# A change to a kernel

A Trainium2 kernel in Tile. Each change is traced through the code before it is run; then its result is given, and at the end why.

## The inputs

From the reference program:

~~~python
D_MODEL = 2048
BATCH = 1
SEQ = 256
DEPTH = 2
HEAD_DIM = 128
N_RET_HEADS = D_MODEL // (2 * HEAD_DIM)
N_NA_HEADS = D_MODEL // (2 * HEAD_DIM)
N_DIFF_HEADS = D_MODEL // (2 * HEAD_DIM)
N_X_HEADS = 4
X_HEAD_DIM = 128
N_MEM = 256
GRID_W = 64
NA_WIN_ROWS = 8
NA_WIN_COLS = 16
RET_CHUNK = 128
ATTN_BLOCK = 128
FFN_HIDDEN = -((-8 * D_MODEL) // (3 * 256)) * 256
RMS_EPS = 1e-6
kernel_name = "hybrid_retention_na_diffattn_encoder"
~~~

The reference program's inputs, by name, type and shape:

~~~text
x: float32 [1, 256, 2048]
mem: float32 [1, 256, 2048]
norm_mix_g: float32 [2, 2048]
norm_xattn_g: float32 [2, 2048]
norm_mem_g: float32 [2, 2048]
norm_ffn_g: float32 [2, 2048]
w_in_ab: float32 [1, 2048, 7168]
ret_decay_fwd: float32 [1, 8]
ret_decay_bwd: float32 [1, 8]
ret_out_g: float32 [1, 128]
na_q_g: float32 [1, 128]
na_k_g: float32 [1, 128]
na_rpb: float32 [1, 8, 15, 31]
w_out_ab: float32 [1, 2048, 2048]
w_in_c: float32 [1, 2048, 6144]
diff_q_g: float32 [1, 128]
diff_k_g: float32 [1, 128]
lambda_q1: float32 [1, 128]
lambda_k1: float32 [1, 128]
lambda_q2: float32 [1, 128]
lambda_k2: float32 [1, 128]
diff_out_g: float32 [1, 256]
w_out_c: float32 [1, 2048, 2048]
w_xq: float32 [2, 2048, 512]
w_xkv: float32 [2, 2048, 1024]
w_xo: float32 [2, 512, 2048]
xq_g: float32 [2, 128]
xk_g: float32 [2, 128]
w_ffn_in: float32 [2, 2048, 11264]
w_ffn_out: float32 [2, 5632, 2048]
~~~

## The kernel

This version passes the check below.

~~~python
import math
from collections import deque
from contextlib import ExitStack
import concourse.bass as bass
import concourse.tile as tile
from concourse import mybir
from concourse._compat import with_exitstack
from concourse.masks import make_identity
F32 = mybir.dt.float32
F32R = mybir.dt.float32r
AF = mybir.ActivationFunctionType
ALU = mybir.AluOpType
AX = mybir.AxisListType
P = 128
D = 2048
T = 256
HD = 128
NB = 512
HID = 5632
EPS = 1e-6
SCALE = HD ** -0.5
LAM_INIT = 0.8 - 0.6 * math.exp(-0.3 * 1)
NEG = -1e30
LAND, MOVE = 2, 5
FFN_GROUPS = ((0, 4), (4, 8), (8, 11))
OPENING = {2: (2, 3), 4: (-1,), 6: (4, 5), 8: (-2,), 10: (6, 7), 12: (-3,), 14: (-4,)}
class Side:
    CAP = 5
    def __init__(self):
        self.tasks = []
        self.now = 0
        self.units = 0
    def add(self, gen, wait=0, cond=None):
        task = {"gen": gen, "at": self.now + wait, "cond": cond, "done": False, "on": False}
        self.tasks.append(task)
        return task
    def _step(self, task):
        task["on"] = True
        try:
            w = next(task["gen"])
            d, task["cond"] = w if isinstance(w, tuple) else (w, None)
            task["at"] = self.now + d
        except StopIteration:
            task["done"] = True
            self.tasks.remove(task)
    def _ready(self, task):
        started = task["on"] or sum(t["on"] for t in self.tasks) < self.CAP
        return started and (task["cond"] is None or task["cond"]())
    def pump(self, n=1):
        self.now += 1
        self.units += 1
        for _ in range(n):
            for task in self.tasks:
                if task["at"] <= self.now and self._ready(task):
                    self._step(task)
                    break
    def drain(self, targets):
        for target in list(targets):
            while not target["done"]:
                ready = [t for t in self.tasks[:self.tasks.index(target) + 1] if self._ready(t)]
                best = min(ready, key=lambda t: t["at"])
                self.now = max(self.now, best["at"])
                self._step(best)
@with_exitstack
def trunk_kernel(
    ctx: ExitStack,
    tc: tile.TileContext,
    x, mem, x_t, mem_t, gains,
    w_in_ab, dec_f, dec_b, rpb_rows, w_out_ab,
    w_in_c, lq1, lk1, lq2, lk2, w_out_c,
    w_xq, w_xkv, w_xo, w_ffn_in, w_ffn_out,
    out,
):
    nc = tc.nc
    def pool(name, bufs, **kw):
        return ctx.enter_context(tc.tile_pool(name=name, bufs=bufs, **kw))
    const = pool("const", 1)
    big = pool("big", 1)
    rawp = pool("rawp", 3)
    hip = pool("hip", 3)
    lop = pool("lop", 3)
    qk = pool("qk", 1)
    vp = pool("vp", 2)
    pp = pool("pp", 2)
    zp = pool("zp", 4)
    sqp = pool("sqp", 1)
    m8 = pool("m8", 1)
    att = pool("att", 7)
    sm = pool("sm", 4)
    dram = pool("dram", 4, space=bass.MemoryType.DRAM)
    ps_acc = pool("ps_acc", 2, space=bass.MemoryType.PSUM)
    ps_t = pool("ps_t", 2, space=bass.MemoryType.PSUM)
    ps_a = pool("ps_a", 2, space=bass.MemoryType.PSUM)
    x_sb = const.tile([P, 2, D], F32, name="x_sb")
    x_v = x[0].rearrange("(t p) d -> p t d", p=P)
    def load_x(b):
        nc.sync.dma_start(x_sb[:, :, b * NB:(b + 1) * NB], x_v[:, :, b * NB:(b + 1) * NB])
    gcol = const.tile([P, P + 11], F32, name="gcol")
    nc.scalar.dma_start(gcol, gains)
    xts = {}
    def load_xt(u):
        xts[u] = att.tile([P, 2, T], F32, tag="att", name="xt")
        nc.sync.dma_start(xts[u], x_t[:, 2 * u:2 * u + 2])
    load_xt(0)
    ident = const.tile([P, P], F32, name="ident")
    make_identity(nc, ident)
    mhalf = const.tile([P, 16], F32, name="mhalf")
    nc.gpsimd.memset(mhalf, -0.5)
    warm = const.tile([P, 1], F32, name="warm")
    nc.scalar.activation(warm, mhalf[:, 0:1], AF.Exp)
    tdiff = const.tile([P, 2, T], F32, name="tdiff")
    nc.gpsimd.iota(tdiff, pattern=[[-P, 2], [1, T]], base=0, channel_multiplier=-1,
                   allow_small_or_imprecise_dtypes=True)
    tabs = tdiff
    wmask = const.tile([P, 64], F32, name="wmask")
    nc.gpsimd.memset(wmask, 0.0)
    for q in range(2):
        lo_v, hi_v = wmask[64 * q:64 * q + 64, 0:48], wmask[64 * q:64 * q + 64, 16:64]
        nc.gpsimd.affine_select(lo_v, lo_v, pattern=[[1, 48]], compare_op=ALU.is_ge,
                                fill=NEG, base=8, channel_multiplier=-1)
        nc.gpsimd.affine_select(hi_v, hi_v, pattern=[[-1, 48]], compare_op=ALU.is_ge,
                                fill=NEG, base=7 - 16, channel_multiplier=1)
    lg = const.tile([P, 16], F32, name="lg")
    nlg = const.tile([P, 16], F32, name="nlg")
    lam = const.tile([P, 1], F32, name="lam")
    c_ret, c_naq, c_nak, c_dq, c_dk, c_do, c_xq, c_xk = 0, 1, 2, 3, 4, 5, 7, 9
    hcol = gcol[:, P:]
    def gain(i, layer, k):
        c = i * 32 + layer * 16 + k
        return gcol[:, c:c + 1]
    def head_gain(c):
        return hcol[:, c:c + 1]
    def params():
        for c, n, f in ((c_naq, 1, SCALE), (c_dq, 1, SCALE), (c_xq, 2, SCALE), (c_do, 2, 1.0 - LAM_INIT)):
            nc.vector.tensor_scalar(hcol[:, c:c + n], hcol[:, c:c + n], f, None, op0=ALU.mult)
        return
        yield
    def decays():
        dec = sm.tile([P, 16], F32, name="dec")
        nc.scalar.dma_start(dec[:, 0:8], dec_f.broadcast_to([P, 8]))
        nc.scalar.dma_start(dec[:, 8:16], dec_b.broadcast_to([P, 8]))
        e_t = sm.tile([P, 16], F32, name="e_t")
        z_t = sm.tile([P, 16], F32, name="z_t")
        z2 = sm.tile([P, 16], F32, name="z2")
        pl = sm.tile([P, 16], F32, name="pl")
        nc.vector.scalar_tensor_tensor(out=e_t, in0=dec, scalar=-1.0, in1=dec, op0=ALU.mult, op1=ALU.min)
        nc.scalar.activation(e_t, e_t, AF.Exp)
        nc.vector.tensor_scalar(z_t, e_t, 2.0, None, op0=ALU.add)
        nc.vector.reciprocal(z_t, z_t)
        nc.vector.tensor_mul(z_t, z_t, e_t)
        nc.vector.tensor_mul(z2, z_t, z_t)
        nc.vector.tensor_scalar(pl, z2, 2.0 / 17.0, 2.0 / 15.0, op0=ALU.mult, op1=ALU.add)
        for n in (13, 11, 9, 7, 5, 3, 1):
            nc.vector.tensor_mul(pl, pl, z2)
            nc.vector.tensor_scalar(pl, pl, 2.0 / n, None, op0=ALU.add)
        nc.vector.tensor_mul(pl, pl, z_t)
        nc.vector.tensor_scalar(nlg, dec, -1.0, 0.0, op0=ALU.mult, op1=ALU.max)
        nc.vector.tensor_add(nlg, nlg, pl)
        nc.vector.tensor_scalar(lg, nlg, -1.0, None, op0=ALU.mult)
        return
        yield
    def lambdas():
        lrow = att.tile([P, 4, HD], F32, tag="att", name="lrow")
        for i, l in enumerate((lq1, lk1, lq2, lk2)):
            nc.scalar.dma_start(lrow[:, i, :], l.broadcast_to([P, HD]))
        lprod = att.tile([P, 2, HD], F32, tag="att", name="lprod")
        lsum = sm.tile([P, 2], F32, name="lsum")
        lr = lrow.rearrange("p (a b) d -> p a b d", b=2)
        nc.vector.tensor_tensor(lprod, lr[:, :, 0, :], lr[:, :, 1, :], op=ALU.mult)
        nc.vector.tensor_reduce(lsum, lprod, axis=AX.X, op=ALU.add)
        nc.scalar.activation(lsum, lsum, AF.Exp)
        nc.vector.scalar_tensor_tensor(out=lam, in0=lsum[:, 1:2], scalar=-1.0, in1=lsum[:, 0:1],
                                       op0=ALU.mult, op1=ALU.add)
        nc.vector.tensor_scalar(lam, lam, LAM_INIT, None, op0=ALU.add)
        return
        yield
    def pair(which, name):
        hi = big.tile([P, 16, T], F32R, tag=f"{which}h", name=f"{name}h")
        lo = big.tile([P, 16, T], F32R, tag=f"{which}l", name=f"{name}l")
        return hi, lo
    side = Side()
    K4 = (0, 512, 1024, 1536)
    KT4 = (0, 4, 8, 12)
    LOOK = 2
    def woven(nblocks, nu, early, lead=2):
        head = [(b, u) for b in range(lead) for u in range(early)]
        head += [(b, u) for b in range(lead) for u in range(early, nu)]
        return head + [(b, u) for b in range(lead, nblocks) for u in range(nu)]
    def by_rows(nblocks, lead):
        head = [(b, 2 * c + u) for c in range(4) for b in range(lead) for u in range(2)]
        return head + [(b, u) for b in range(lead, nblocks) for u in range(8)]
    plan = []
    def phase(w2, rows, cols, order=None):
        nu = 2 * len(rows)
        plan.append((w2, rows, cols, order or [(b, u) for b in range(len(cols)) for u in range(nu)]))
    four = tuple(b * NB for b in range(4))
    cols_ab = [c + gi * NB for gi in range(2) for c in (4096, 5120, 6144)]
    cols_ab += [c + gi * NB for gi in range(2) for c in (0, 1024, 2048)] + [3072, 3072 + NB]
    cols_c = [c + b * NB for b in range(4) for c in (0, 2048, 4096)]
    start = [(b, 2 * c + u) for c in range(4) for b in range(2) for u in range(2)]
    start += [(b, u) for b in range(2, len(cols_ab)) for u in range(8)]
    for layer in range(2):
        j = layer // 2
        if layer % 2 == 0:
            phase(w_in_ab[j], K4, cols_ab, start)
            phase(w_out_ab[j], (1024, 1536, 0, 512), four, woven(4, 8, 6))
        else:
            phase(w_in_c[j], K4, cols_c, woven(len(cols_c), 8, 6))
            phase(w_out_c[j], K4, four, woven(4, 8, 6))
        phase(w_xkv[layer], K4, (0,))
        phase(w_xq[layer], K4, (0,))
        phase(w_xkv[layer], K4, (NB,))
        phase(w_xo[layer], (0,), four, woven(4, 2, 1))
        for g0, g1 in FFN_GROUPS:
            n = 2 * (g1 - g0)
            cols = [c + b * NB for b in range(g0, g1) for c in (0, HID)]
            phase(w_ffn_in[layer], K4, cols, by_rows(n, 4) if g0 == 0 else None)
            phase(w_ffn_out[layer], tuple(b * NB for b in range(g0, g1)), four, woven(4, n, n - 2))
    units = [(i, b, u) for i, ph in enumerate(plan) for b, u in ph[3]]
    ahead = deque()
    raws = {}
    at = {"unit": 0, "phase": 0}
    def prepare():
        i, b, u = units[at["unit"]]
        w2, rows, cols, _ = plan[i]
        c, h = u // 2, u % 2
        if (i, b, c) not in raws:
            raw = raws[i, b, c] = rawp.tile([P, 4, NB], F32, name="raw")
            src = w2[rows[c]:rows[c] + 512, cols[b]:cols[b] + NB].rearrange("(k p) n -> p k n", p=P)
            if at["unit"] == 0:
                nc.sync.dma_start(raw[:, 0:2], src[:, 0:2])
                load_xt(1)
                nc.sync.dma_start(raw[:, 2:4], src[:, 2:4])
            else:
                nc.sync.dma_start(raw, src)
            for what in OPENING.get(at["unit"], ()):
                (load_xt if what >= 0 else load_x)(what if what >= 0 else -1 - what)
        raw = raws[i, b, c]
        if h:
            del raws[i, b, c]
        wh = hip.tile([P, 2, NB], F32R, name="wh")
        wl = lop.tile([P, 2, NB], F32R, name="wl")
        for j in ((0, 1), (1, 2)) if at["unit"] == 0 else ((0, 2),):
            js, rs = slice(*j), slice(2 * h + j[0], 2 * h + j[1])
            nc.scalar.copy(wh[:, js], raw[:, rs])
            nc.vector.tensor_sub(wl[:, js], raw[:, rs], wh[:, js])
        ahead.append((wh, wl))
        at["unit"] += 1
    def gemm(kts, src, epi, gate=None, steps=1, wide=False):
        hi, lo = src
        w2, rows, cols, order = plan[at["phase"]]
        at["phase"] += 1
        nu = 2 * len(rows)
        accs, left = {}, {}
        for b, u in order:
            side.drain((gate or {}).get(u, ()))
            if b not in accs:
                pools = ((ps_acc, f"acc{t}") for t in range(2))
                if wide and b in (2, 3):
                    pools = ((ps_t, "pt"), (ps_t, "pt")) if b == 2 else ((ps_a, "pa"), (ps_a, "pa"))
                accs[b] = [q.tile([P, NB], F32, tag=tag, name=f"acc{t}") for t, (q, tag) in enumerate(pools)]
                left[b] = nu
            while len(ahead) <= LOOK and at["unit"] < len(units):
                prepare()
            wh, wl = ahead.popleft()
            acc = accs[b]
            first, left[b] = left[b] == nu, left[b] - 1
            last = left[b] == 0
            for t in range(2):
                ts = slice(t * P, (t + 1) * P)
                for j in range(2):
                    kt = kts[u // 2] + 2 * (u % 2) + j
                    nc.tensor.matmul(acc[t], lhsT=hi[:, kt, ts], rhs=wh[:, j], start=first and j == 0, stop=False)
                    nc.tensor.matmul(acc[t], lhsT=hi[:, kt, ts], rhs=wl[:, j], start=False, stop=False)
                    nc.tensor.matmul(acc[t], lhsT=lo[:, kt, ts], rhs=wh[:, j], start=False, stop=last and j == 1)
            if last:
                epi(b, acc)
            side.pump(steps)
    def rsqrt_mean(dst, ss, n):
        w = dst.shape[-1] if len(dst.shape) == 2 else dst.shape[1] * dst.shape[2]
        nc.vector.tensor_scalar(dst, ss, 1.0 / n, EPS, op0=ALU.mult, op1=ALU.add)
        mh = mhalf[:, :w]
        if len(dst.shape) == 3:
            mh = mh.rearrange("p (a b) -> p a b", b=dst.shape[2])
        nc.gpsimd.tensor_tensor(dst, dst, mh, op=ALU.pow)
    def square_sum(dst, src):
        junk = sqp.tile([P, NB], F32, tag="sq", name="junk")
        nc.scalar.activation(junk, src, AF.Square, accum_out=dst)
    def turn(srcs, u):
        pt = ps_t.tile([P, 2, T], F32, tag="pt", name="pt")
        for j in range(2):
            for t in range(2):
                c = (2 * u + j) * P
                nc.tensor.transpose(pt[:, j, t * P:(t + 1) * P], srcs[t][:, c:c + P], ident)
        return pt
    def gained(dst, kt, src, g):
        hi, lo = dst[0][:, kt], dst[1][:, kt]
        nc.scalar.activation(hi, src, AF.Copy, scale=g)
        nc.vector.scalar_tensor_tensor(out=lo, in0=src, scalar=g, in1=hi.bitcast(F32),
                                       op0=ALU.mult, op1=ALU.subtract)
    def feed_turned(dst, u, src, gi, layer):
        for j in range(2):
            k = 2 * u + j
            gained(dst, k, src[:, j], gain(gi, layer, k))
    def feed_first(dst, u):
        feed_turned(dst, u, xts.pop(u), 0, 0)
        return
        yield
    def block_sums(srcs, b, ssr):
        for t in range(2):
            square_sum(ssr[0][:, t, b:b + 1], srcs[t])
        if b == 3:
            finish_rstd(ssr)
        return
        yield
    def finished(tasks):
        tasks = list(tasks)
        return lambda: all(t["done"] for t in tasks)
    def regroup(srcs, room=""):
        if room == "m8":
            both = m8.tile([P, 2, 4 * T], F32, tag="m8", name="zz")
            zt, zT = both[:, 0], both[:, 1]
        elif room:
            zt, zT = (qk.tile([P, 4 * T], F32, tag=room + x, name="zz") for x in "hl")
        else:
            zt, zT = (vp.tile([P, 4 * T], F32, tag="v" + x, name="zz") for x in "hl")
        zt = zt.rearrange("p (j k t b) -> p j k t b", j=4, k=4, t=2)
        for t in range(2):
            nc.vector.transpose(zt[:, :, :, t], srcs[t].rearrange("p (k j a) -> p j k a", j=4, a=32))
        zd = dram.tile([4, 32, 4, T], F32, name="zd")
        nc.sync.dma_start(zd.rearrange("i a j n -> (i a) (j n)"), zt.rearrange("p j k t b -> p (j k t b)"))
        yield LAND
        for j in range(4):
            nc.gpsimd.dma_start(zT[32 * j:32 * j + 32].rearrange("a (i n) -> a i n", i=4),
                                zd[:, :, j].rearrange("i a n -> a i n"))
        yield MOVE - LAND
        return zT.rearrange("p (i k t b) -> p i k t b", i=4, k=4, t=2)
    def feed_turns(dst, b, u, srcs, gi, layer, ssr):
        pt = turn(srcs, u)
        for j in range(2):
            k = 4 * b + 2 * u + j
            gained(dst, k, pt[:, j], gain(gi, layer, k))
        square_sum(ssr[0][:, u, b:b + 1], srcs[u])
        return
        yield
    def feed(dst, b, srcs, gi, layer, ssr, room):
        for t in range(2):
            square_sum(ssr[0][:, t, b:b + 1], srcs[t])
        if b == 3:
            finish_rstd(ssr)
        zT = yield from regroup(srcs, room)
        for k in range(4):
            g = gain(gi, layer, 4 * b + k)
            hi, lo = (x[:, 4 * b + k].rearrange("p (t i b) -> p t i b", t=2, i=4) for x in dst)
            src = zT[:, :, k].rearrange("p i t b -> p t i b")
            nc.scalar.activation(hi, src, AF.Copy, scale=g)
            for t in range(2):
                nc.vector.scalar_tensor_tensor(out=lo[:, t], in0=src[:, t], scalar=g, in1=hi[:, t].bitcast(F32),
                                               op0=ALU.mult, op1=ALU.subtract)
    def feed_x(dst, b, gi, layer, ssr, room=""):
        return [side.add(feed(dst, b, x_block(b), gi, layer, ssr, room))] * 2
    def split(hi, lo, src):
        nc.scalar.copy(hi, src)
        nc.vector.tensor_sub(lo, src, hi)
    def product(out, lhs, rhs, start, stop):
        (lh, ll), (rh, rl) = lhs, rhs
        nc.tensor.matmul(out, lhsT=lh, rhs=rh, start=start, stop=False)
        nc.tensor.matmul(out, lhsT=lh, rhs=rl, start=False, stop=False)
        nc.tensor.matmul(out, lhsT=ll, rhs=rh, start=False, stop=stop)
    def part(pair, *index):
        return tuple(x[(slice(None),) + index] for x in pair)
    def gained_pair(dst, src, g):
        hi, lo = dst
        nc.scalar.activation(hi, src, AF.Copy, scale=g)
        dims = "p a b -> p (a b)"
        nc.vector.scalar_tensor_tensor(
            out=lo.rearrange(dims), in0=src.rearrange(dims), scalar=g, in1=hi.bitcast(F32).rearrange(dims),
            op0=ALU.mult, op1=ALU.subtract)
    def evac(acc, rstd):
        zs = []
        for t in range(2):
            z = zp.tile([P, NB], F32, tag="z", name="z")
            nc.scalar.activation(z, acc[t], AF.Copy, scale=rstd[0][:, t:t + 1])
            zs.append(z)
        return zs
    def heads_T(zs, dst, g):
        for u in range(2):
            pt = turn(zs, u)
            gained_pair(part(dst, slice(2 * u, 2 * u + 2)), pt, g)
            if u == 0:
                yield 0
    def head_sums(srcs):
        ss = sm.tile([P, 2, 4], F32, name="ss")
        for t in range(2):
            sq = sqp.tile([P, NB], F32, tag="sq", name="sq")
            nc.scalar.activation(sq, srcs[t], AF.Square)
            nc.vector.tensor_reduce(ss[:, t, :], sq.rearrange("p (h d) -> p h d", d=HD), axis=AX.X, op=ALU.add)
        return ss
    def head_scale(dst, src, rr, t):
        nc.vector.tensor_tensor(dst.rearrange("p (h d) -> p h d", d=HD), src.rearrange("p (h d) -> p h d", d=HD),
                                rr[:, t, :].unsqueeze(2).broadcast_to([P, 4, HD]), op=ALU.mult)
    def turned(name):
        return tuple(qk.tile([P, 4, T], F32R, name=name + x) for x in "hl")
    def normed_T(acc, rstd, gc, name, wait=4):
        r1, r2 = rstd
        ss = head_sums(acc)
        rr = sm.tile([P, 2, 4], F32, name="rr")
        nc.vector.tensor_tensor(ss, ss, r2.unsqueeze(2).broadcast_to([P, 2, 4]), op=ALU.mult)
        rsqrt_mean(rr, ss, HD)
        nc.vector.tensor_tensor(rr, rr, r1.unsqueeze(2).broadcast_to([P, 2, 4]), op=ALU.mult)
        zs = []
        for t in range(2):
            z = zp.tile([P, NB], F32, tag="z", name="z")
            head_scale(z, acc[t], rr, t)
            zs.append(z)
        d = turned(name)
        return d, side.add(heads_T(zs, d, head_gain(gc)), wait)
    def plain_T(acc, rstd, name, mul):
        zs = evac(acc, rstd)
        d = turned(name)
        return d, side.add(heads_T(zs, d, mul), 3)
    def prepared(g):
        return lambda: all(n in g and g[n]["done"] for n in ("tq", "tk"))
    def tokens(acc, rstd):
        d = tuple(vp.tile([P, 2, NB], F32, name="v" + x).bitcast(F32R) for x in "hl")
        for t in range(2):
            hi, lo = part(d, t)
            r = rstd[0][:, t:t + 1]
            nc.scalar.activation(hi, acc[t], AF.Copy, scale=r)
            nc.vector.scalar_tensor_tensor(out=lo, in0=acc[t], scalar=r, in1=hi.bitcast(F32),
                                           op0=ALU.mult, op1=ALU.subtract)
        return d
    def plain_tokens(acc, rstd):
        d = vp.tile([P, 2, NB], F32, name="vh")
        for t in range(2):
            nc.scalar.activation(d[:, t], acc[t], AF.Copy, scale=rstd[0][:, t:t + 1])
        return d
    def scores(lhs, rhs, h):
        ps = ps_a.tile([P, 2, T], F32, tag="pa", name="pa_s")
        for t in range(2):
            product(ps[:, t], part(lhs, h, slice(t * P, (t + 1) * P)), part(rhs, h), True, True)
        return ps
    def att_pair(src):
        d = tuple(pp.tile([P, 2, T], F32R, name="p" + x) for x in "hl")
        split(*d, src)
        return d
    def softmax_exp(src, pr):
        mx = sm.tile([P, 2], F32, name="mx")
        se = sm.tile([P, 2], F32, name="se")
        rc = sm.tile([P, 2], F32, name="rc")
        nc.vector.tensor_reduce(mx, src, axis=AX.X, op=ALU.max, negate=True)
        for t in range(2):
            nc.scalar.activation(pr[:, t], src[:, t], AF.Exp, bias=mx[:, t:t + 1], accum_out=se[:, t:t + 1])
        nc.vector.reciprocal(rc, se)
        return rc
    def transpose_p(pr):
        pt = ps_t.tile([P, 2, T], F32, tag="pt", name="pt")
        for s in range(2):
            for t in range(2):
                nc.tensor.transpose(pt[:, s, t * P:(t + 1) * P], pr[:, t, s * P:(s + 1) * P], ident)
        return att_pair(pt)
    def attend(g, h, dst, kt, bias=None):
        ps = scores(g["q"], g["k"], h)
        pr = att.tile([P, 2, T], F32, tag="att", name="pr")
        if bias is not None:
            bv = bias[:, h].rearrange("p t (r c) -> p (t r) c", c=64)
            nc.vector.tensor_tensor(bv, bv, wmask.unsqueeze(1).broadcast_to([P, 8, 64]), op=ALU.add)
            nc.vector.tensor_tensor(pr, ps, bias[:, h], op=ALU.add)
        rc = softmax_exp(ps if bias is None else pr, pr)
        for t in range(2):
            nc.vector.tensor_scalar(pr[:, t], pr[:, t], rc[:, t:t + 1], None, op0=ALU.mult)
        yield g.get("wait", 4)
        pT = transpose_p(pr)
        yield 1, lambda: "v" in g
        v = g["v"]
        po = ps_a.tile([P, T], F32, tag="pa", name="pa_o")
        for s in range(2):
            product(po, part(v, s, slice(h * HD, (h + 1) * HD)), part(pT, s), s == 0, s == 1)
        split(dst[0][:, kt], dst[1][:, kt], po)
    def na_bias(j, gi, g, behind=None):
        bias = g["bias"] = m8.tile([P, 4, 2, T], F32, tag="m8", name="bias")
        if behind is not None:
            nc.gpsimd.tensor_copy(bias[:, 0, :, 0:8], behind.rearrange("p (t c) -> p t c", t=2))
        for t in range(2):
            for q in range(2):
                qr = 2 * t + q
                src = rpb_rows[j, gi * 4:gi * 4 + 4, :, 3 - qr:7 - qr, :]
                nc.gpsimd.dma_start(bias[64 * q:64 * q + 64, :, t, :], src.rearrange("h p r c -> p h (r c)"))
        return
        yield
    def ret_head(g, h, hd):
        dm = att.tile([P, 2, T], F32, tag="att", name="dm")
        nc.vector.tensor_scalar(dm, tdiff, nlg[:, 8 + hd:9 + hd], None, op0=ALU.mult)
        nc.vector.scalar_tensor_tensor(
            out=dm.rearrange("p s t -> p (s t)"), in0=tdiff.rearrange("p s t -> p (s t)"),
            scalar=lg[:, hd:hd + 1], in1=dm.rearrange("p s t -> p (s t)"), op0=ALU.mult, op1=ALU.min)
        nc.scalar.activation(dm, dm, AF.Exp)
        ps = scores(g["k"], g["q"], h)
        nc.vector.tensor_tensor(dm, ps, dm, op=ALU.mult)
        yield 3, lambda: "v" in g
        v = g["v"]
        po = ps_a.tile([P, 2, HD], F32, tag="pa", name="pa_r")
        for t in range(2):
            for s in range(2):
                nc.tensor.matmul(po[:, t], lhsT=dm[:, s, t * P:(t + 1) * P],
                                 rhs=v[:, s, h * HD:(h + 1) * HD], start=s == 0, stop=s == 1)
        nc.vector.tensor_copy(g["ro"][:, :, h * HD:(h + 1) * HD], po)
        g["n"] += 1
        if g["n"] == 4:
            ro = [g["ro"][:, t, :] for t in range(2)]
            ss = head_sums(ro)
            rr = sm.tile([P, 2, 4], F32, name="rr")
            rsqrt_mean(rr, ss, HD)
            for t in range(2):
                head_scale(ro[t], ro[t], rr, t)
    def gate_T(zs, oT, kt, g):
        for u in range(2):
            pt = turn(zs, u)
            gained_pair(part(oT, slice(kt + 2 * u, kt + 2 * u + 2)), pt, g)
            yield 0
    def retention_na(j, hT, rstd, oT, gate):
        groups = [{"n": 0} for gi in range(4)]
        groups[0]["tb"] = side.add(na_bias(j, 0, groups[0], hT[0][:, 4, 0:16].bitcast(F32)), 6)
        tails = []
        def epi(b, acc):
            if b < 12:
                gi, part = b // 3, b % 3
                g = groups[gi]
                if gi < 2:
                    if part == 0:
                        g["q"], g["tq"] = normed_T(acc, rstd, c_naq + j, "qT")
                    elif part == 1:
                        g["k"], g["tk"] = normed_T(acc, rstd, c_nak + j, "kT")
                        side.drain([g["tb"], small[0]])
                        heads = [side.add(attend(g, h, oT, 8 + gi * 4 + h, bias=g["bias"]), cond=prepared(g))
                                 for h in range(4)]
                        if gi == 0:
                            groups[1]["tb"] = side.add(na_bias(j, 1, groups[1]), cond=finished(heads))
                    else:
                        g["v"] = tokens(acc, rstd)
                elif part == 0:
                    side.drain(small)
                    g["q"], g["tq"] = plain_T(acc, rstd, "qT", 1.0)
                elif part == 1:
                    g["k"], g["tk"] = plain_T(acc, rstd, "kT", SCALE)
                    if gi == 2:
                        ro = m8.tile([P, 2, 2, NB], F32, tag="m8", name="ro")
                        groups[2]["ro"], groups[3]["ro"] = ro[:, 0], ro[:, 1]
                    g["tasks"] = [side.add(ret_head(g, h, (gi - 2) * 4 + h), cond=prepared(g)) for h in range(4)]
                else:
                    g["v"] = plain_tokens(acc, rstd)
            else:
                gi = b - 12
                g = groups[2 + gi]
                side.drain(g["tasks"])
                zs = []
                for t in range(2):
                    sg = zp.tile([P, NB], F32, tag="z", name="sg")
                    nc.scalar.activation(sg, acc[t], AF.Silu, scale=rstd[0][:, t:t + 1])
                    nc.vector.tensor_mul(sg, sg, g["ro"][:, t, :])
                    zs.append(sg)
                tails.append(side.add(gate_T(zs, oT, gi * 4, head_gain(c_ret + j)), 2))
        gemm(KT4, hT, epi, gate=gate)
        side.drain(tails[:1])
        return {6: tails}
    def diff_head(g, hh, h, j, oT):
        slope = 2.0 ** (-8.0 * (h + 1) / 8)
        prs = []
        for m in range(2):
            ps = scores(g["q"], g["k"], 2 * hh + m)
            pr = att.tile([P, 2, T], F32, tag="att", name="pr")
            nc.vector.scalar_tensor_tensor(
                out=pr.rearrange("p s t -> p (s t)"), in0=tabs.rearrange("p s t -> p (s t)"),
                scalar=-slope, in1=ps.rearrange("p s t -> p (s t)"), op0=ALU.mult, op1=ALU.add)
            prs.append((pr, softmax_exp(pr, pr)))
            if m == 0:
                yield 0
        (p0, r0), (p1, r1) = prs
        nc.vector.tensor_scalar(r1, r1, lam[:, 0:1], None, op0=ALU.mult)
        for t in range(2):
            nc.vector.tensor_scalar(p1[:, t], p1[:, t], r1[:, t:t + 1], None, op0=ALU.mult)
            nc.vector.scalar_tensor_tensor(out=p0[:, t], in0=p0[:, t], scalar=r0[:, t:t + 1], in1=p1[:, t],
                                           op0=ALU.mult, op1=ALU.subtract)
        yield 3
        aT = transpose_p(p0)
        yield 1, lambda: "v" in g
        v = g["v"]
        po = ps_a.tile([P, 2, T], F32, tag="pa", name="pa_d")
        for t in range(2):
            for s in range(2):
                product(po[:, t], part(aT, s, slice(t * P, (t + 1) * P)), part(v, s, slice(hh * T, (hh + 1) * T)),
                        s == 0, s == 1)
        do = att.tile([P, 2, T], F32, tag="att", name="do")
        ss = sm.tile([P, 2], F32, name="ssd")
        rr = sm.tile([P, 2], F32, name="rrd")
        for t in range(2):
            junk = sqp.tile([P, NB], F32, tag="sq", name="junk")
            nc.scalar.activation(junk[:, :T], po[:, t], AF.Square, accum_out=ss[:, t:t + 1])
        rsqrt_mean(rr, ss, T)
        for t in range(2):
            nc.vector.tensor_scalar(do[:, t], po[:, t], rr[:, t:t + 1], None, op0=ALU.mult)
        yield 2
        pt = ps_t.tile([P, 2, T], F32, tag="pt", name="pt")
        for e in range(2):
            for t in range(2):
                nc.tensor.transpose(pt[:, e, t * P:(t + 1) * P], do[:, t, e * P:(e + 1) * P], ident)
        for e in range(2):
            gained(oT, 2 * h + e, pt[:, e], head_gain(c_do + 2 * j + e))
    def diff_attention(j, hT, rstd, oT, gate):
        groups = [{} for _ in range(4)]
        def epi(i, acc):
            b, part = i // 3, i % 3
            g = groups[b]
            if part == 0:
                g["q"], g["tq"] = normed_T(acc, rstd, c_dq + j, "qT")
            elif part == 1:
                g["k"], g["tk"] = normed_T(acc, rstd, c_dk + j, "kT")
                g["tasks"] = [side.add(diff_head(g, hh, 2 * b + hh, j, oT), cond=prepared(g)) for hh in range(2)]
            else:
                g["v"] = tokens(acc, rstd)
        gemm(KT4, hT, epi, gate=gate)
        for b in range(3):
            side.drain(groups[b]["tasks"])
        return {6: groups[3]["tasks"]}
    def new_ss(name):
        return (sm.tile([P, 2, 4], F32, name=name), sm.tile([P, 2], F32, name=name + "r"),
                sm.tile([P, 2], F32, name=name + "q"))
    def finish_rstd(ssr):
        ss, rstd, r2 = ssr
        nc.vector.tensor_reduce(r2, ss, axis=AX.X, op=ALU.add)
        rsqrt_mean(rstd, r2, D)
        nc.vector.tensor_mul(r2, rstd, rstd)
    def x_block(b):
        return [x_sb[:, t, b * NB:(b + 1) * NB] for t in range(2)]
    def add_x(acc, b):
        for t, xb in enumerate(x_block(b)):
            nc.vector.tensor_tensor(xb, acc[t], xb, op=ALU.add)
    which = "AB"
    hT = pair(which[0], "hT")
    ssr = new_ss("ssx")
    tasks = [side.add(feed_first(hT, u), 2 * u - 2, lambda u=u: u in xts) for u in range(8)]
    sums = [side.add(block_sums(x_block(b), b, ssr), 7 + 2 * b) for b in range(4)]
    small = [side.add(params(), 8), side.add(decays(), 40), side.add(lambdas(), 42)]
    def by_unit(tasks):
        return {u: tasks[u:u + 1] for u in range(8)}
    gate = by_unit(tasks)
    gate[7] = gate[7] + sums
    mssr = (const.tile([P, 2, 4], F32, name="ssm"), const.tile([P, 2], F32, name="ssmr"),
            const.tile([P, 2], F32, name="ssmq"))
    for layer in range(2):
        j = layer // 2
        A, B = which
        oT = pair(B, "oT")
        if layer % 2 == 0:
            gate = retention_na(j, hT, ssr[1:], oT, gate)
            kts = (8, 12, 0, 4)
        else:
            nc.vector.scalar_tensor_tensor(out=tabs, in0=tdiff, scalar=-1.0, in1=tdiff, op0=ALU.mult, op1=ALU.max)
            gate = diff_attention(j, hT, ssr[1:], oT, gate)
            kts = KT4
        mT = pair(A, "mT")
        m_v = mem[0].rearrange("(t p) d -> p t d", p=P)
        def mem_block(b):
            if layer == 0:
                mb = [att.tile([P, NB], F32, tag="att", name="mb") for _ in range(2)]
                for t in range(2):
                    nc.sync.dma_start(mb[t], m_v[:, t, b * NB:(b + 1) * NB])
            mts = [att.tile([P, 2, T], F32, tag="att", name="mt") for _ in range(2)]
            for u in range(2):
                nc.sync.dma_start(mts[u], mem_t[:, 4 * b + 2 * u:4 * b + 2 * u + 2])
            yield 2
            for u in range(2):
                feed_turned(mT, 2 * b + u, mts[u], 2, layer)
                yield 1
            if layer == 0:
                if b == 3:
                    side.drain(mtasks[:3])
                yield from block_sums(mb, b, mssr)
        mtasks = [side.add(mem_block(b)) for b in range(4)]
        gemm(kts, oT, lambda b, acc: add_x(acc, b), gate=gate)
        side.drain(mtasks)
        hT = pair(B, "hTx")
        ssr = new_ss("ssx")
        tasks = [t for b in range(4) for t in feed_x(hT, b, 1, layer, ssr, ("", "", "qT", "m8")[b])]
        g = {"wait": 3}
        def epi_k(b, acc):
            g["k"], g["tk"] = normed_T(acc, mssr[1:], c_xk + layer, "kT")
        def epi_q(b, acc):
            g["q"], g["tq"] = normed_T(acc, ssr[1:], c_xq + layer, "qT")
        def epi_v(b, acc):
            g["v"] = tokens(acc, mssr[1:])
        gemm(KT4, mT, epi_k)
        gemm(KT4, hT, epi_q, gate=by_unit(tasks))
        xo = m8.tile([P, 2, 4, T], F32R, tag="m8", name="xo")
        xo = (xo[:, 0], xo[:, 1])
        heads = [side.add(attend(g, h, xo, h), cond=prepared(g)) for h in range(4)]
        gemm(KT4, mT, epi_v, steps=2)
        hT = pair(B, "hTf")
        ssr = new_ss("ssx")
        tasks = []
        def epi_xo(b, acc):
            add_x(acc, b)
            if b == 0:
                tasks.extend(side.add(feed_turns(hT, b, u, x_block(b), 3, layer, ssr), u) for u in range(2))
            else:
                tasks.extend(feed_x(hT, b, 3, layer, ssr, ("", "", "qT", "kT")[b]))
        gemm((0,), xo, epi_xo, gate={0: heads[:2], 1: heads[2:]}, steps=2)
        gate = by_unit(tasks)
        def act_T(aT, zs, kt):
            zT = yield from regroup(zs)
            for t in range(2):
                split(*(x[:, kt:kt + 4, t * P:(t + 1) * P].rearrange("p k (i b) -> p k i b", i=4) for x in aT),
                      zT[:, :, :, t].rearrange("p i k b -> p k i b"))
        for g0, g1 in FFN_GROUPS:
            aT = pair(A, "aT")
            n = g1 - g0
            sgs, atasks = {}, []
            def epi_in(i, acc):
                blk = i // 2
                r1 = ssr[1]
                if i % 2 == 0:
                    sgs[blk] = [zp.tile([P, NB], F32, tag="z", name="sg") for _ in range(2)]
                    for t in range(2):
                        nc.scalar.activation(sgs[blk][t], acc[t], AF.Silu, scale=r1[:, t:t + 1])
                    return
                for t in range(2):
                    nc.vector.scalar_tensor_tensor(out=sgs[blk][t], in0=acc[t], scalar=r1[:, t:t + 1],
                                                   in1=sgs[blk][t], op0=ALU.mult, op1=ALU.mult)
                atasks.append(side.add(act_T(aT, sgs[blk], 4 * blk)))
            gemm(KT4, hT, epi_in, gate=gate, wide=g0 == 0)
            gate = None
            kts = tuple(4 * b for b in range(n))
            last = g1 == 11
            side.drain(atasks[:-1])
            if last and layer == 0:
                hN = pair(B, "hT")
                ssn = new_ss("ssx")
                tasks = []
            def epi_out(b, acc):
                add_x(acc, b)
                if last and layer == 0:
                    tasks.extend(feed_x(hN, b, 0, 1, ssn))
                elif last:
                    for t, xb in enumerate(x_block(b)):
                        nc.scalar.dma_start(out[0][t * P:(t + 1) * P, b * NB:(b + 1) * NB], xb)
            gemm(kts, aT, epi_out, gate={2 * n - 2: atasks[-1:]})
        if layer == 0:
            hT, ssr = hN, ssn
            gate = by_unit(tasks)
        which = which[::-1]
_INS = ["x", "mem", "x_t", "mem_t", "gains",
        "w_in_ab", "ret_decay_fwd", "ret_decay_bwd", "na_rpb", "w_out_ab",
        "w_in_c", "lambda_q1", "lambda_k1", "lambda_q2", "lambda_k2", "w_out_c",
        "w_xq", "w_xkv", "w_xo", "w_ffn_in", "w_ffn_out"]
def kernel(**inputs):
    import numpy as _np
    import concourse.bacc as _bacc
    from concourse.bass_utils import run_bass_kernel_spmd as _run
    nc = _bacc.Bacc("TRN2", target_bir_lowering=False, num_devices=1)
    given = {name: _np.asarray(a) for name, a in inputs.items()}
    for name in ("x", "mem"):
        given[f"{name}_t"] = given[name][0].T.reshape(16, P, T).transpose(1, 0, 2)
    given["gains"] = _np.concatenate(
        [given[n].reshape(-1, P) for n in ("norm_mix_g", "norm_xattn_g", "norm_mem_g", "norm_ffn_g", "ret_out_g",
                                           "na_q_g", "na_k_g", "diff_q_g", "diff_k_g", "diff_out_g", "xq_g",
                                           "xk_g")]).T
    arrays, args = {}, []
    for name in _INS:
        a = given[name]
        if name == "na_rpb":
            a = _np.pad(a[:, :, 4:11], ((0, 0), (0, 0), (0, 0), (48, 48)))
            a = _np.stack([a[..., 63 - c:127 - c] for c in range(64)], axis=2)
        a = arrays[f"in_{name}"] = _np.ascontiguousarray(a)
        args.append(nc.dram_tensor(f"in_{name}", a.shape, mybir.dt.from_np(a.dtype), kind="ExternalInput").ap())
    args.append(nc.dram_tensor("out_0", (1, T, D), F32, kind="ExternalOutput").ap())
    with tile.TileContext(nc) as tc:
        trunk_kernel(tc, *args)
    r = _run(nc, [arrays], core_ids=[0])
    return r.results[0]["out_0"]
~~~

## The check

Each version is built for the chip and then run in the instruction-level simulator with its race detector on. The run must end, and the outputs must be finite and agree with the reference within bounds. A version can fail by a data race, a semaphore race, a deadlock, NaN or inf, wrong values, a read of memory that it has not written, or a refusal by the build. The simulator fills memory that was never written with NaN and refuses most reads of bytes that still belong to an earlier tile. Tile gives a tile its slot at its first write; tiles of one tag take their slots in the order in which the code first writes them, while other ready work may be reordered; a deadlock over slots is found when the kernel is built. The race detector takes semaphore waits and drains, with what follows from them, as order. Queue order serves between TensorE's matmuls and transposes, except in the row-tile case below; on another engine it does not order a compute instruction's write after an earlier compute instruction's read, whatever the distance. It also counts as data races, when nothing orders them, two engines on one PSUM bank and 32-partition quadrant, reads included; two matmuls from different row tiles of one tiling mode into one bank and quadrant; and two Pool instructions in which different Q7 cores both read or both write the same 16 partitions, the cores being counted from each operand's start partition. A wait on an engine's compute instruction covers its earlier compute instructions. Most reads of SBUF or PSUM bytes last written under another tensor's name are refused, padding included.

## Change 1, to the kernel above

~~~diff
--- before.py
+++ after.py
@@ -189,6 +189,15 @@
     def by_rows(nblocks, lead):
         head = [(b, 2 * c + u) for c in range(4) for b in range(lead) for u in range(2)]
         return head + [(b, u) for b in range(lead, nblocks) for u in range(8)]
+    def by_pairs(nblocks, lead):
+        seq = by_rows(lead, lead) if lead else []
+        for b in range(lead, nblocks, 2):
+            std = [(b + x, 2 * c + h) for c in (1, 2, 3) for x in range(2) for h in range(2)]
+            seq += std[:2]
+            for p in range(7):
+                seq += [(b, ("seven", p)), std[2 + p]]
+            seq += std[9:]
+        return seq
     plan = []
     def phase(w2, rows, cols, order=None):
         nu = 2 * len(rows)
@@ -214,14 +223,48 @@
         for g0, g1 in FFN_GROUPS:
             n = 2 * (g1 - g0)
             cols = [c + b * NB for b in range(g0, g1) for c in (0, HID)]
-            phase(w_ffn_in[layer], K4, cols, by_rows(n, 4) if g0 == 0 else None)
+            phase(w_ffn_in[layer], K4, cols, by_pairs(n, 4 if g0 == 0 else 0))
             phase(w_ffn_out[layer], tuple(b * NB for b in range(g0, g1)), four, woven(4, n, n - 2))
     units = [(i, b, u) for i, ph in enumerate(plan) for b, u in ph[3]]
+    sevens = {}
+    for n, (i, b, u) in enumerate(units):
+        if u == ("seven", 0):
+            sevens[n - 6], sevens[n - 4] = (i, b, 0), (i, b, 1)
     ahead = deque()
     raws = {}
     at = {"unit": 0, "phase": 0}
+    seven_raw = {}
+    def load_seven(i, b, x):
+        w2, rows, cols, _ = plan[i]
+        raw = seven_raw[x] = qk.tile([P, 4, NB], F32, tag=("qT", "kT")[x], name="raw7")
+        nc.sync.dma_start(raw, w2[rows[0]:rows[0] + 512, cols[b + x]:cols[b + x] + NB].rearrange(
+            "(k p) n -> p k n", p=P))
+    def prepare_seven(p):
+        (b11, b21), (b12, b22) = ([r[:, :, j] for j in range(2)] for r in (
+            seven_raw[x].rearrange("p (h j) n -> p h j n", j=2) for x in range(2)))
+        t1, t3, t2, t4 = b11, b12, b22, b21
+        src = (b11, b22, b21, t1, t3, t2, t4)[p]
+        wh = hip.tile([P, 2, NB], F32R, name="wh")
+        wl = lop.tile([P, 2, NB], F32R, name="wl")
+        nc.scalar.copy(wh, src)
+        nc.vector.tensor_sub(wl, src, wh)
+        if p == 0:
+            nc.vector.tensor_sub(t1, b12, b11)
+        elif p == 1:
+            nc.vector.tensor_sub(t3, b22, b12)
+        elif p == 3:
+            nc.vector.tensor_sub(t2, b22, t1)
+        elif p == 4:
+            nc.vector.tensor_sub(t4, b21, t2)
+        ahead.append((wh, wl))
+        at["unit"] += 1
     def prepare():
         i, b, u = units[at["unit"]]
+        if at["unit"] in sevens:
+            load_seven(*sevens[at["unit"]])
+        if isinstance(u, tuple):
+            prepare_seven(u[1])
+            return
         w2, rows, cols, _ = plan[i]
         c, h = u // 2, u % 2
         if (i, b, c) not in raws:
@@ -246,7 +289,10 @@
             nc.vector.tensor_sub(wl[:, js], raw[:, rs], wh[:, js])
         ahead.append((wh, wl))
         at["unit"] += 1
-    def gemm(kts, src, epi, gate=None, steps=1, wide=False):
+    BANKS = (((ps_acc, "acc0"), (ps_acc, "acc1")) * 2, ((ps_t, "pt"),) * 2 + ((ps_a, "pa"),) * 2)
+    def bank(place, name):
+        return place[0].tile([P, NB], F32, tag=place[1], name=name)
+    def gemm(kts, src, epi, gate=None, steps=1, wide=False, sums=None):
         hi, lo = src
         w2, rows, cols, order = plan[at["phase"]]
         at["phase"] += 1
@@ -254,7 +300,12 @@
         accs, left = {}, {}
         for b, u in order:
             side.drain((gate or {}).get(u, ()))
-            if b not in accs:
+            pair = sums is not None and b >= (4 if wide else 0)
+            home = (b // 2 + (not wide)) % 2
+            if pair and b not in accs:
+                accs[b] = [bank(BANKS[home][2 * (b % 2) + t], f"acc{t}") for t in range(2)]
+                left[b] = 6
+            elif b not in accs:
                 pools = ((ps_acc, f"acc{t}") for t in range(2))
                 if wide and b in (2, 3):
                     pools = ((ps_t, "pt"), (ps_t, "pt")) if b == 2 else ((ps_a, "pa"), (ps_a, "pa"))
@@ -263,8 +314,11 @@
             while len(ahead) <= LOOK and at["unit"] < len(units):
                 prepare()
             wh, wl = ahead.popleft()
+            if isinstance(u, tuple):
+                seven(u[1], b, accs, (wh, wl), src, sums, BANKS[1 - home])
+                continue
             acc = accs[b]
-            first, left[b] = left[b] == nu, left[b] - 1
+            first, left[b] = left[b] == (6 if pair else nu), left[b] - 1
             last = left[b] == 0
             for t in range(2):
                 ts = slice(t * P, (t + 1) * P)
@@ -273,9 +327,51 @@
                     nc.tensor.matmul(acc[t], lhsT=hi[:, kt, ts], rhs=wh[:, j], start=first and j == 0, stop=False)
                     nc.tensor.matmul(acc[t], lhsT=hi[:, kt, ts], rhs=wl[:, j], start=False, stop=False)
                     nc.tensor.matmul(acc[t], lhsT=lo[:, kt, ts], rhs=wh[:, j], start=False, stop=last and j == 1)
+            if pair:
+                combine(b, u)
             if last:
-                epi(b, acc)
+                epi(b, acc, *((combined[b % 2],) if pair else ()))
             side.pump(steps)
+    pure, combined = {}, {}
+    def seven(p, b, accs, weights, src, sums, places):
+        wh, wl = weights
+        name = ("p1", "p3", "p2", "p5", "p7", "p6", "p4")[p]
+        if name in ("p1", "p5", "p7", "p6"):
+            acc = pure[name] = bank(places[("p1", "p5", "p7", "p6").index(name)], name)
+        else:
+            acc = {"p2": accs[b][0], "p4": accs[b][1], "p3": accs[b + 1][0]}[name]
+        for h in range(2):
+            k, t = {"p1": (0, 0), "p2": (1, 0), "p4": (1, 1)}.get(name, (0, 0))
+            if name in ("p1", "p2", "p4"):
+                lh, ll = (x[:, 2 * h + k, t * P:(t + 1) * P] for x in src)
+            else:
+                lh, ll = (x[:, {"p5": 0, "p6": 1, "p7": 2, "p3": 3}[name]] for x in sums[h])
+            own = name in pure
+            nc.tensor.matmul(acc, lhsT=lh, rhs=wh[:, h], start=own and h == 0, stop=False)
+            nc.tensor.matmul(acc, lhsT=lh, rhs=wl[:, h], start=False, stop=False)
+            nc.tensor.matmul(acc, lhsT=ll, rhs=wh[:, h], start=False, stop=own and h == 1)
+    def combine(b, u):
+        def add(dst, acc, other):
+            nc.vector.tensor_tensor(dst, acc, other, op=ALU.add)
+        def new():
+            return att.tile([P, NB], F32, tag="att", name="us")
+        if (b % 2, u) == (1, 2):
+            first = new()
+            nc.scalar.copy(first, pure["p1"])
+            combined[0] = [first]
+        elif (b % 2, u) == (1, 5):
+            u2, v = new(), new()
+            add(u2, pure["p6"], combined[0][0])
+            add(v, pure["p5"], u2)
+            combined[0].append(u2)
+            combined[1] = [v]
+        elif (b % 2, u) == (0, 6):
+            u3 = combined[0][1]
+            add(u3, pure["p7"], u3)
+            w = new()
+            add(w, pure["p5"], u3)
+            combined[1].append(w)
+            pure.clear()
     def rsqrt_mean(dst, ss, n):
         w = dst.shape[-1] if len(dst.shape) == 2 else dst.shape[1] * dst.shape[2]
         nc.vector.tensor_scalar(dst, ss, 1.0 / n, EPS, op0=ALU.mult, op1=ALU.add)
@@ -321,7 +417,8 @@
             both = m8.tile([P, 2, 4 * T], F32, tag="m8", name="zz")
             zt, zT = both[:, 0], both[:, 1]
         elif room:
-            zt, zT = (qk.tile([P, 4 * T], F32, tag=room + x, name="zz") for x in "hl")
+            both = qk.tile([P, 2, 4 * T], F32, tag=room, name="zz")
+            zt, zT = both[:, 0], both[:, 1]
         else:
             zt, zT = (vp.tile([P, 4 * T], F32, tag="v" + x, name="zz") for x in "hl")
         zt = zt.rearrange("p (j k t b) -> p j k t b", j=4, k=4, t=2)
@@ -335,14 +432,25 @@
                                 zd[:, :, j].rearrange("i a n -> a i n"))
         yield MOVE - LAND
         return zT.rearrange("p (i k t b) -> p i k t b", i=4, k=4, t=2)
-    def feed_turns(dst, b, u, srcs, gi, layer, ssr):
+    def feed_turns(dst, b, u, srcs, gi, layer, ssr, sums):
         pt = turn(srcs, u)
         for j in range(2):
             k = 4 * b + 2 * u + j
             gained(dst, k, pt[:, j], gain(gi, layer, k))
         square_sum(ssr[0][:, u, b:b + 1], srcs[u])
-        return
-        yield
+        yield 0
+        a = att.tile([P, 2, T], F32, tag="att", name="parts")
+        for j in range(2):
+            nc.scalar.activation(a[:, j], pt[:, j], AF.Copy, scale=gain(gi, layer, 4 * b + 2 * u + j))
+        (a11, a21), (a12, a22) = ([a[:, j, t * P:(t + 1) * P] for t in range(2)] for j in range(2))
+        s = att.tile([P, 4, P], F32, tag="att", name="sums")
+        s1, s2, s3, s4 = (s[:, n] for n in range(4))
+        nc.vector.tensor_tensor(s1, a21, a22, op=ALU.add)
+        nc.vector.tensor_tensor(s2, s1, a11, op=ALU.subtract)
+        nc.vector.tensor_tensor(s3, a11, a21, op=ALU.subtract)
+        nc.vector.tensor_tensor(s4, a12, s2, op=ALU.subtract)
+        sums[u] = tuple(pp.tile([P, 4, P], F32R, tag="p" + x, name="s" + x) for x in "hl")
+        split(*sums[u], s)
     def feed(dst, b, srcs, gi, layer, ssr, room):
         for t in range(2):
             square_sum(ssr[0][:, t, b:b + 1], srcs[t])
@@ -400,7 +508,8 @@
         nc.vector.tensor_tensor(dst.rearrange("p (h d) -> p h d", d=HD), src.rearrange("p (h d) -> p h d", d=HD),
                                 rr[:, t, :].unsqueeze(2).broadcast_to([P, 4, HD]), op=ALU.mult)
     def turned(name):
-        return tuple(qk.tile([P, 4, T], F32R, name=name + x) for x in "hl")
+        both = qk.tile([P, 2, 4, T], F32R, tag=name, name=name)
+        return both[:, 0], both[:, 1]
     def normed_T(acc, rstd, gc, name, wait=4):
         r1, r2 = rstd
         ss = head_sums(acc)
@@ -698,10 +807,11 @@
         hT = pair(B, "hTf")
         ssr = new_ss("ssx")
         tasks = []
+        sums = {}
         def epi_xo(b, acc):
             add_x(acc, b)
             if b == 0:
-                tasks.extend(side.add(feed_turns(hT, b, u, x_block(b), 3, layer, ssr), u) for u in range(2))
+                tasks.extend(side.add(feed_turns(hT, b, u, x_block(b), 3, layer, ssr, sums), u) for u in range(2))
             else:
                 tasks.extend(feed_x(hT, b, 3, layer, ssr, ("", "", "qT", "kT")[b]))
         gemm((0,), xo, epi_xo, gate={0: heads[:2], 1: heads[2:]}, steps=2)
@@ -715,9 +825,13 @@
             aT = pair(A, "aT")
             n = g1 - g0
             sgs, atasks = {}, []
-            def epi_in(i, acc):
+            def epi_in(i, acc, more=None):
                 blk = i // 2
                 r1 = ssr[1]
+                if more:
+                    for t in range(2):
+                        nc.vector.tensor_tensor(more[t], acc[t], more[t], op=ALU.add)
+                    acc = more
                 if i % 2 == 0:
                     sgs[blk] = [zp.tile([P, NB], F32, tag="z", name="sg") for _ in range(2)]
                     for t in range(2):
@@ -727,7 +841,7 @@
                     nc.vector.scalar_tensor_tensor(out=sgs[blk][t], in0=acc[t], scalar=r1[:, t:t + 1],
                                                    in1=sgs[blk][t], op0=ALU.mult, op1=ALU.mult)
                 atasks.append(side.add(act_T(aT, sgs[blk], 4 * blk)))
-            gemm(KT4, hT, epi_in, gate=gate, wide=g0 == 0)
+            gemm(KT4, hT, epi_in, gate=gate, wide=g0 == 0, sums=sums)
             gate = None
             kts = tuple(4 * b for b in range(n))
             last = g1 == 11
~~~

### Trace

1. The hunks in order.
 - `by_pairs` builds a new unit order with `("seven", p)` units.
 - The `w_ffn_in` phases use it.
 - `sevens`, `load_seven` and `prepare_seven` add 8 KiB `raw7` tiles in `qk` tags `qT` and `kT`, with in-place DVE differences.
 - `prepare` dispatches to them.
 - `BANKS`, `bank` and `gemm` place paired accumulators in `acc0`/`acc1` or `pt`/`pa`.
 - `seven` issues seven products. `combine` uses `att` tiles named `us`.
 - `regroup` and `turned` merge two 4 KiB tags into one 8 KiB tile.
 - `feed_turns` gains a second step that writes `sums` in `pp` tags `ph`/`pl`.
 - `epi_xo` passes `sums`, and `epi_in` accepts `more`.

2. Unit order. For a pair, `std` holds 12 units and the sequence has 19: (b,2), (b,3), s0, (b+1,2), s1, (b+1,3), s2, (b,4), s3, (b,5), s4, (b+1,4), s5, (b+1,5), s6, (b,6), (b,7), (b+1,6), (b+1,7). Each block has six standard units, which agrees with `left[b] = 6`. Units 0 and 1 (rows 0 to 511) are covered by the seven.

3. Is the algebra right? In `raw7`, `(h j)` splits four row tiles, so b11 and b21 are j=0,1 of the left column block and b12, b22 of the right. The left operands are t rows by j columns, and `(a11, a21), (a12, a22)` matches. s1=a21+a22, s2=s1-a11, s3=a11-a21, s4=a12-s2. On the right t1=b12-b11, t3=b22-b12, t2=b22-t1, and t4=b21-t2, a negated form. p2 and p4 accumulate into `accs[b][0]` and `accs[b][1]`, p3 into `accs[b + 1][0]`. The outputs are p1+p2; p1+p6+p7 plus the p4 of negated t4; p1+p6+p5+p3; and p1+p6+p7+p5. These are the four Winograd results. The index map `{"p5": 0, "p6": 1, "p7": 2, "p3": 3}` follows s1, s2, s3, s4.

4. Does an in-place difference destroy an operand still needed? p=0 reads b11, then overwrites it with b12-b11. p=1 reads b22, then overwrites b12, which t1 has already used. p=2 reads b21. p=3 reads t1, then b22 becomes t2. p=4 reads t3, then b21 becomes t4. p=5 reads t2 and p=6 reads t4. Every source is intact at its read. Each overwrite follows `nc.scalar.copy(wh, src)` and `tensor_sub(wl, src, wh)` in code on the same tile, so Tile records the order.

5. Accumulation flags. The first write to `accs[b]` is (b,2), where `left[b] == 6` gives start. `accs[b+1]` starts at (b+1,2), before s1 uses it. p2 and p4 use `start=False` after those starts, and p4 at s6 precedes (b,7), the last. A pure product owns a bank and starts at h=0. By the Trainium skill's PSUM page, a first matmul clears bits over its bank; no two groups share one here, since each tile is a full 2 KiB bank. This is sound.

6. Bank count. `ps_acc` has four banks, `ps_t` two, `ps_a` two. In the wide gemm, b=4,5 have home 0 (four `acc` banks) and pures in pt, pt, pa, pa. Blocks 0 and 1 filled both slots of each `acc` tag, and their epilogues are written before unit 32; block 2's pt and block 3's pa likewise. b=6,7 have home 1: accumulators in pt, pt, pa, pa, pures in acc0, acc1, acc0, acc1. The previous pures end with `add(w, pure["p5"], u3)` at (4,6), before (6,2). Non-wide groups begin with home 1 after `ffn_out`, which leaves only `acc` tiles, all read by `add_x`. The alternation continues for three or four pairs. Can a slot wait for something written later? Every release is earlier in code, so no cycle forms.

7. `combine` timing. (b+1,2) follows s0, so p1 exists. (b+1,5) follows s5, so p5 and p6 exist; v reads u2 before p7 is added at (b,6). `combined[0]` is complete at (b,7) and `combined[1]` at (b+1,7). The next pair rewrites the lists only after both epilogues. Four `att` tiles per pair against seven slots: the next pair's fourth tile reuses one read at an earlier epilogue. Each DVE add has one PSUM input.

8. `raw7` slots. In the wide phase s0 is at 34, so loads come at prepared units 28 and 30. Unit 28 is prepared at position 26. Positions 16 to 25 drain gates u=4 to 7, which finish the feeds with rooms `qT` and `kT`; their reads precede the overwrite. For the second pair s0 is 53 and loads are at 47 and 49, after s6 at 46 has been prepared. In later groups the first pair's loads fall in the last units of `ffn_out`, where `regroup` uses `vp`. The previous reads come first, and both tiles are fully written before s0.

9. Could the sync queue block itself on a `raw7` slot? The DMA at 47 waits for the copies of unit 46, which need a `hip` slot freed by unit 43's matmuls and data loaded earlier. Nothing there lies behind the waiting DMA.

10. `feed_turns`. It holds `pt` across `yield 0`. Two tasks hold both `pt` slots, and no other `pt` user is written until the wide gemm's block 2 at position 4. Gates u=0 and u=1 drain both tasks at positions 0 and 1, so `sums` exists long before s0. `square_sum` stays in the first step; block 3's `finish_rstd` is added later. The `pp` tiles are 2 KiB, the same as `att_pair`, with two slots per tag. `heads` are drained before `epi_xo` runs for b=0, and no other `pp` tile is written until the next layer. Thus `sums[0]` and `sums[1]` keep both slots safely.

11. Merged `qk` tiles: 8 KiB each replaces two of 4 KiB, so space is equal. The halves are slices of an F32R tile or an F32 `zz`, with `zt` filled by the transposes and `zT` by four 32-partition DMAs. All bytes read are written under their own name. New matmul operands `sums` and `wh`/`wl` are F32R written by ACT and DVE.

12. `zp` and `vp` load: a seven unit skips `side.pump`, so a pair gives 12 pumps. `act_T` transposes at its first pump, and the third block's `sgs` come after that. `CAP = 5` is not blocked, as started tasks stay ready. This does not stall.

13. Weighing: no step leaves a fault. The riskiest access is `raw7` overwriting slots of the `zz` and earlier `raw7` tiles; the gate drains and the `n - 6`, `n - 4` offsets close it. Numerically, fp32 sums with the high and low split lose only rounding. The forecast is a pass, with residual doubt about slot release order.

Verdict before the run: it passes the check (chance of passing: 86 in 100).

### Result

The version passed the check. It also gave the right result on a Trainium2 chip.

## Why change 1 passed

A near version read memory that it had not written, or went out of bounds:

~~~text
RuntimeError: Attempt to read data for psum tensor acc0_5194 (id: 137) accessed memory that's potentially conflicting with
  - acc0_4570 (line 312, id: 129)
~~~

From that version to this one:

~~~diff
--- before.py
+++ after.py
@@ -241,5 +241,5 @@
             "(k p) n -> p k n", p=P))
     def prepare_seven(p):
-        (b11, b21), (b12, b22) = ((r[:, :, j] for j in range(2)) for r in (
+        (b11, b21), (b12, b22) = ([r[:, :, j] for j in range(2)] for r in (
             seven_raw[x].rearrange("p (h j) n -> p h j n", j=2) for x in range(2)))
         t1, t3, t2, t4 = b11, b12, b22, b21
@@ -319,5 +319,5 @@
                 continue
             acc = accs[b]
-            first, left[b] = left[b] == nu, left[b] - 1
+            first, left[b] = left[b] == (6 if pair else nu), left[b] - 1
             last = left[b] == 0
             for t in range(2):
@@ -443,5 +443,5 @@
         for j in range(2):
             nc.scalar.activation(a[:, j], pt[:, j], AF.Copy, scale=gain(gi, layer, 4 * b + 2 * u + j))
-        (a11, a21), (a12, a22) = ((a[:, j, t * P:(t + 1) * P] for t in range(2)) for j in range(2))
+        (a11, a21), (a12, a22) = ([a[:, j, t * P:(t + 1) * P] for t in range(2)] for j in range(2))
         s = att.tile([P, 4, P], F32, tag="att", name="sums")
         s1, s2, s3, s4 = (s[:, n] for n in range(4))
~~~

The easiest place to break was the start flag of the paired accumulators. A paired block gets `left[b] = 6`, because its other two units are replaced by the seven products, while `nu = 2 * len(rows)` is 8. The line `first, left[b] = left[b] == (6 if pair else nu), left[b] - 1` makes `first` true at (b,2), so `start=first and j == 0` opens each bank before the `start=False` products p2, p3 and p4 join it.

The near version compared with `nu`. Its count ran from 6 to 1, so `first` was never true and no matmul opened those banks. The message fits: `acc0_5194` read bytes conflicting with `acc0_4570`. The quoted line 312, counted from the hunk's position, is the ordinary branch `accs[b] = [q.tile(...)...]`, so the older tile is an ordinary accumulator. The newer is likely block 4's in the wide gemm, the first paired block to take `acc0`.

The other two hunks mend a second fault, which this message does not report. With inner generators, the unpacking runs the outer generator to its end before it reads an inner one, so `r` and `j` already hold their last values. Then b11 and b21 are b12 and b22, and a11 and a21 are a12 and a22, which would give wrong values; the lists read `r` and `j` at once.

The deciding rule comes from the check and the message: most reads of bytes last written under another tensor's name are refused. The Trainium skill's PSUM page adds that a matmul without `first_mm` accumulates where the bit is still set. On a chip the near version would therefore likely add stale sums (not run).

The trace in hindsight. Steps 2 and 5 decided it: six standard units per paired block, and a start at (b,2) before p2, p4 and p3. Step 3's match of the blocks is true only because the inner comprehensions are lists, which the step did not say. Recounted, the 19 units per pair, s0 at 34 and 53, loads at 28, 30, 47 and 49, and the four `us` tiles per pair all hold. 

Step 13 ranked the `raw7` overwrite as riskiest; the near run broke instead at the flag that step 5 had closed. The pass settles for this version the doubt over slot release order and, within the check's bounds, the rounding of the seven-product form. Step 10 and step 11 rest on tags following `name`, which the passing build does not contradict.

To carry over. When a change moves part of an accumulation group's units elsewhere, check that the test which sets `start` uses the new unit count, and that every `start=False` product into that bank comes after it.
